# A change to a kernel

A Trainium2 kernel in Tile for eight cores. Each change is traced through the code before it is run; then its result is given, and at the end why.

## The inputs

From the reference program:

~~~python
D_MODEL = 1024
BATCH = 1
SEQ = 512
DEPTH = 2
D_MIX = D_MODEL
LRU_WIDTH = D_MIX // 2
LRU_BLOCKS = 8
LRU_BLOCK = LRU_WIDTH // LRU_BLOCKS
LRU_CONV = 4
LRU_C = 8.0
RET_HEADS = 4
RET_WIDTH = D_MIX // 4
RET_HEAD_DIM = RET_WIDTH // RET_HEADS
RET_CHUNK = 128
ROPE_BASE = 10000.0
HG_HEADS = 4
HG_WIDTH = D_MIX // 4
HG_HEAD_DIM = HG_WIDTH // HG_HEADS
HG_CHUNK = 64
IN_SPLITS = [LRU_WIDTH, LRU_WIDTH] + [RET_WIDTH] * 4 + [HG_WIDTH] * 4
IN_COLS = sum(IN_SPLITS)
D_FF = ((8 * D_MODEL // 3 + 255) // 256) * 256
FFN_CONV = 3
NORM_EPS = 1e-6
kernel_name = "hymba_style_rglru_retention_hgrn2_convffn"
_drawn_inputs = setup_float32
def setup_float32(seed: int = 0) -> dict:
    key = jax.random.key(0)
    ks = jax.random.split(key, 24)
    f32 = jnp.float32
    nrm = lambda k, shape, s: jax.random.normal(k, shape, f32) * s
    u = jax.random.uniform(ks[9], (DEPTH, LRU_WIDTH), f32, 0.9, 0.999)
    a0 = u ** (1.0 / LRU_C)
    lam = jnp.log(a0) - jnp.log1p(-a0)
    return {
        "x": nrm(ks[0], (BATCH, SEQ, D_MODEL), 1.0),
        "norm1_w": 1.0 + nrm(ks[1], (DEPTH, D_MODEL), 0.02),
        "w_in": nrm(ks[2], (DEPTH, D_MODEL, IN_COLS), D_MODEL ** -0.5),
        "lru_conv_w": nrm(ks[3], (DEPTH, LRU_CONV, LRU_WIDTH), LRU_CONV ** -0.5),
        "lru_conv_b": nrm(ks[4], (DEPTH, LRU_WIDTH), 0.01),
        "lru_wa": nrm(ks[5], (DEPTH, LRU_BLOCKS, LRU_BLOCK, LRU_BLOCK), LRU_BLOCK ** -0.5),
        "lru_ba": nrm(ks[6], (DEPTH, LRU_WIDTH), 0.01),
        "lru_wx": nrm(ks[7], (DEPTH, LRU_BLOCKS, LRU_BLOCK, LRU_BLOCK), LRU_BLOCK ** -0.5),
        "lru_bx": nrm(ks[8], (DEPTH, LRU_WIDTH), 0.01),
        "lru_lambda": lam,
        "ret_norm_w": 1.0 + nrm(ks[10], (DEPTH, RET_WIDTH), 0.02),
        "hg_lower_bounds": nrm(ks[11], (DEPTH, HG_WIDTH), 0.5),
        "hg_norm_w": 1.0 + nrm(ks[12], (DEPTH, HG_WIDTH), 0.02),
        "w_out": nrm(ks[13], (DEPTH, D_MIX, D_MODEL), D_MIX ** -0.5),
        "norm2_w": 1.0 + nrm(ks[14], (DEPTH, D_MODEL), 0.02),
        "ffn_w_up": nrm(ks[15], (DEPTH, D_MODEL, 2 * D_FF), D_MODEL ** -0.5),
        "ffn_conv_w": nrm(ks[16], (DEPTH, FFN_CONV, 2 * D_FF), FFN_CONV ** -0.5),
        "ffn_conv_b": nrm(ks[17], (DEPTH, 2 * D_FF), 0.01),
        "ffn_w_down": nrm(ks[18], (DEPTH, D_FF, D_MODEL), D_FF ** -0.5),
        "final_norm_w": 1.0 + nrm(ks[19], (D_MODEL,), 0.02),
    }
def setup_float32(seed=0):
    import zlib
    import numpy as np
    out = dict(_drawn_inputs(seed))
    spreads = {}
    factors = {'lru_ba': 64.0,
     'lru_bx': 64.0,
     'ret_norm_w': 6.514,
     'hg_lower_bounds': 2.922,
     'hg_norm_w': 6.799,
     'norm2_w': 2.776,
     'ffn_conv_b': 5.553,
     'final_norm_w': 8.037,
     'lru_conv_b': 4.355}
    for name, (base, spread) in spreads.items():
        noise = np.random.default_rng([zlib.crc32(name.encode()), seed]).standard_normal(out[name].shape)
        drawn = base * np.exp(spread * noise) if base else spread * noise
        out[name] = __import__('jax').numpy.asarray(drawn.astype(out[name].dtype))
    for name, factor in factors.items():
        out[name] = (out[name] * factor).astype(out[name].dtype)
    return out
def setup_inputs():
    return {k: jnp.asarray(v).astype(jnp.bfloat16) for k, v in setup_float32(0).items()}
~~~

## The kernel

This version passes the check below. Parts that the changes do not touch are left out, as marked.

~~~python
import numpy as np
import ml_dtypes
import concourse.bass as bass
from concourse import mybir
BF = mybir.dt.bfloat16
F32 = mybir.dt.float32
U16 = mybir.dt.uint16
A = mybir.AluOpType
AF = mybir.ActivationFunctionType
X = mybir.AxisListType.X
S = 512
HS = 256
D = 1024
DFF = 2816
FC = DFF // 8
FT = [(0, 128), (128, 128), (256, 96)]
EPS = 1e-6
GROUPS = [list(range(8))]
LEVELS = [1, 2, 4, 8, 16, 32]
GELU_C = 0.7978845608028654
EXPECT = 1500
MANUAL = {mybir.EngineType.PE, mybir.EngineType.Activation, mybir.EngineType.DVE, mybir.EngineType.Pool}
def input_shard_spec():
    eight = ("core_a", "core_b", "hbm")
    return {
        "w_out": (None, None, eight),
        "ffn_w_down": (None, eight, None),
    }
def _bf(a):
    return np.ascontiguousarray(a.astype(ml_dtypes.bfloat16))
def _rope_tables():
    inv = 10000.0 ** (-np.arange(0, 64, 2, dtype=np.float64) / 64)
    ang = np.arange(S, dtype=np.float64)[None, :] * inv[:, None]
    cos, sin = np.cos(ang), np.sin(ang)
    base = np.concatenate([cos, cos, -sin, sin], axis=0)
    out = np.zeros((4, 128, 2, S), np.float64)
    t = np.arange(S, dtype=np.float64)
    for h in range(4):
        lg = np.log1p(-(2.0 ** (-5.0 - h)))
        out[h, :, 0] = base * np.exp(t * lg)
        out[h, :, 1] = base * np.exp(-t * lg) * (64.0 ** -0.5)
    return _bf(out.reshape(4 * 128, 2 * S))
def _level_masks():
    m = np.arange(128)[:, None]
    n = np.arange(64)[None, :]
    out = np.zeros((128, len(LEVELS), 64), np.uint16)
    for i, s in enumerate(LEVELS):
        out[:, i] = ((m // (2 * s)) == (n // s)) & ((m % (2 * s)) < s)
    return out.reshape(128, -1)
def _consts():
    eye = np.eye(128)
    tri = np.triu(np.ones((128, 128)))
    stk = np.concatenate([np.eye(64), np.eye(64)], 0)
    return _bf(np.concatenate([eye, tri, np.ones((128, 128)), tri, stk], axis=1))
def kernel(tc, ins, outs):
    nc = tc.nc
    out = outs[0]
    PE, DVE, ACT, POOL, SP = nc.tensor, nc.vector, nc.scalar, nc.gpsimd, nc.sync
    c_cst = nc.inline_tensor(_consts(), name="c_cst")
    c_msk = nc.inline_tensor(_level_masks(), name="c_msk")
    c_rope = nc.inline_tensor(_rope_tables(), name="c_rope")
    with tc.sbuf_pool(name="const", bufs=1) as cp, tc.sbuf_pool(name="recv", bufs=1) as rp:
        spid = SP.partition_id()
        apid = POOL.partition_id()
        pid = nc.partition_id()
        o64 = (spid % 4) * 64
        o128 = (spid % 4) * 128
        own = spid * 128
        hbase = spid * 64 + 1024 + (spid // 4) * 768
        fg = spid * FC
        xr = cp.tile([128, 4, D], BF, name="xr")
        def load_x(i):
            SP.dma_start(out=xr[:, i, :], in_=ins["x"][0, i * 128:(i + 1) * 128, :])
        load_x(0)
        load_x(1)
        cst = cp.tile([128, 576], BF, name="cst")
        ACT.dma_start(out=cst[:], in_=c_cst[:])
        ident, pmask, ones, stk = cst[:, 0:128], cst[:, 128:512], cst[:, 256:384], cst[:, 512:576]
        ao64 = (apid % 4) * 64
        ao128 = (apid % 4) * 128
        aown = apid * 128
        nrow = cp.tile([8, 128], BF, name="nrow")
        ACT.dma_start(out=nrow[:], in_=ins["norm1_w"][0].rearrange("(k p) -> k p", p=128))
        prow = cp.tile([25, 128], BF, name="prow")
        POOL.memset(prow[:], 0.0)
        aid = ACT.partition_id()
        cid128 = (aid % 4) * 128
        ACT.dma_start(out=prow[0:8, :], in_=ins["lru_conv_w"][:, :, bass.ds(cid128, 128)].rearrange("l k c -> (l k) c"))
        wA, wL, wo1, wo2, wu, wd = [], [], [], [], [], []
        for l in range(2):
            wA.append(cp.tile([128, 8, 4, 64], BF, name=f"wA{l}"))
            wL.append(cp.tile([128, 8, 2, 128], BF, name=f"wL{l}"))
            wo1.append(cp.tile([128, 4, 128], BF, name=f"wo1{l}"))
            wo2.append(cp.tile([128, 4, 128], BF, name=f"wo2{l}"))
            wu.append(cp.tile([128, 8, 2, FC], BF, name=f"wu{l}"))
            wd.append(cp.tile([128, 3, D], BF, name=f"wd{l}"))
        frow = cp.tile([16, FC], BF, name="frow")
        xown = cp.tile([128, 4, 128], BF, name="xown")
        pc = cp.tile([128, 25], F32, name="pc")
        pn = cp.tile([128, 8], F32, name="pn")
        fp = cp.tile([128, 3, 16], F32, name="fp")
        mhalf = cp.tile([128, 4], F32, name="mhalf")
        POOL.memset(mhalf[:], -0.5)
        R = {}
        for h in range(2):
            R["y1", h] = rp.tile([128, 8, HS], BF, name=f"y1a{h}")
            R["y2", h] = rp.tile([128, 12, HS], BF, name=f"y2a{h}")
            R["m", h] = rp.tile([128, 8, 260], BF, name=f"rm{h}")
            R["d", h] = rp.tile([128, 8, HS], BF, name=f"rd{h}")
            R["n", h] = rp.tile([128, 8, 260], BF, name=f"rn{h}")
        def program(arm, cc, wp, pm, pl_, pf_, px):
            keys = [(a, l, h) for l in range(2) for a in ("y1", "y2", "m", "d", "x") for h in range(2)]
            sems = dict(zip(keys, cc.sems))
            def psm(name="psm"):
                return pm.tile([128, 512], F32, name=name, tag="m")
            def psf(name="psf"):
                return pf_.tile([128, 512], F32, name=name, tag="f")
            def psx(name="psx"):
                return px.tile([128, 512], F32, name=name, tag="x")
            def w(shape, dt, name, bufs=1, tag=None):
                return wp.tile(shape, dt, name=name, tag=tag or name, bufs=bufs)
            def load_lru(l):
                for j in range(2):
                    SP.dma_start(out=wL[l][:, :, j, :], in_=ins["w_in"][l][:, bass.ds(o128 + j * 512, 128)].rearrange("(k p) c -> p k c", p=128))
            def load_head(l, order):
                for j in order:
                    SP.dma_start(out=wA[l][:, :, j, :], in_=ins["w_in"][l][:, bass.ds(hbase + j * 256, 64)].rearrange("(k p) c -> p k c", p=128))
            def load_out(l):
                wo = ins["w_out"][l]
                SP.dma_start(out=wo1[l][:], in_=wo[0:512, :].rearrange("(k p) c -> p k c", p=128))
                SP.dma_start(out=wo2[l][0:64], in_=wo[512:768, :].rearrange("(k p) c -> p k c", p=64))
                SP.dma_start(out=wo2[l][64:128], in_=wo[768:1024, :].rearrange("(k p) c -> p k c", p=64))
            def load_ffn(l):
                u = ins["ffn_w_up"][l]
                for k0 in range(0, 8, 4):
                    for j in range(2):
                        SP.dma_start(out=wu[l][:, k0:k0 + 4, j, :],
                                     in_=u[k0 * 128:(k0 + 4) * 128, bass.ds(fg + j * DFF, FC)].rearrange("(k p) c -> p k c", p=128))
                d = ins["ffn_w_down"][l]
                for i, (r0, rn) in enumerate(FT):
                    SP.dma_start(out=wd[l][0:rn, i, :], in_=d[r0:r0 + rn, :])
            if arm == 0:
                load_lru(0)
                load_head(0, (0, 1))
# ... lines 145 to 148 left out
                POOL.memset(wbd[:], 0.0)
                for j, nm in enumerate(("lru_wa", "lru_wx")):
                    for b in range(2):
                        SP.dma_start(out=wbd[b * 64:(b + 1) * 64, :, j, b * 64:(b + 1) * 64],
                                     in_=ins[nm][:, bass.ds((spid % 4) * 2 + b, 1), :, :].rearrange("l o i j -> i (l o) j"))
                rope = w([128, 2, S], BF, "rope")
                SP.dma_start(out=rope[:], in_=c_rope[bass.ds(o128, 128), :].rearrange("p (a t) -> p a t", a=2))
            else:
                load_head(0, (1, 0, 2, 3))
                load_x(2)
                load_x(3)
                msk = w([128, len(LEVELS), 64], U16, "msk")
                SP.dma_start(out=msk[:], in_=c_msk[:].rearrange("p (a t) -> p a t", a=len(LEVELS)))
            load_out(0)
            SP.dma_start(out=xown[:], in_=ins["x"][0, :, bass.ds(own, 128)].rearrange("(i p) c -> p i c", p=128))
            for j in range(2):
                SP.dma_start(out=frow[j * 6:j * 6 + 6, :], in_=ins["ffn_conv_w"][:, :, bass.ds(fg + j * DFF, FC)].rearrange("l k c -> (l k) c"))
                SP.dma_start(out=frow[12 + j * 2:14 + j * 2, :], in_=ins["ffn_conv_b"][:, bass.ds(fg + j * DFF, FC)])
            load_ffn(0)
            def transposed_bf(tile):
                return tile[:].bitcast(BF)
            pt = psm("ppn")
            PE.transpose(transposed_bf(pt)[:, 0:8], nrow[:], ident[0:8, 0:8])
            DVE.tensor_copy(pn[:], transposed_bf(pt)[:, 0:8])
            if arm == 0:
                for r, nm in ((8, "lru_conv_b"), (10, "lru_ba"), (12, "lru_bx"), (14, "lru_lambda")):
                    POOL.dma_start(out=prow[r:r + 2, :], in_=ins[nm][:, bass.ds(ao128, 128)])
                POOL.dma_start(out=prow[23:25, 0:64], in_=ins["ret_norm_w"][:, bass.ds(ao64, 64)])
            else:
                for hh in range(2):
                    POOL.dma_start(out=prow[21:23, hh * 64:(hh + 1) * 64], in_=ins["hg_lower_bounds"][:, bass.ds(ao64, 64)])
                POOL.dma_start(out=prow[23:25, 64:128], in_=ins["hg_norm_w"][:, bass.ds(ao64, 64)])
            def chan_params():
                for r, nm in ((16, "norm1_w"), (18, "norm2_w")):
                    POOL.dma_start(out=prow[r:r + 2, :], in_=ins[nm][:, bass.ds(aown, 128)])
                POOL.dma_start(out=prow[20:21, :], in_=ins["final_norm_w"][bass.ds(aown, 128)].rearrange("(o c) -> o c", o=1))
                pt = psm("ppc")
                PE.transpose(transposed_bf(pt)[:, 0:25], prow[:], ident[0:25, 0:25])
                DVE.tensor_copy(pc[:], transposed_bf(pt)[:, 0:25])
            def ffn_params():
                for i, (r0, rn) in enumerate(FT):
                    pt = psx("pfp")
                    PE.transpose(transposed_bf(pt)[0:rn, 0:16], frow[:, r0:r0 + rn], ident[0:16, 0:16])
                    DVE.tensor_copy(fp[0:rn, i, :], transposed_bf(pt)[0:rn, 0:16])
                    if arm == 0:
                        DVE.tensor_scalar(fp[0:rn, i, 6:12], fp[0:rn, i, 6:12], 0.5, None, A.mult)
                        DVE.tensor_scalar(fp[0:rn, i, 14:16], fp[0:rn, i, 14:16], 0.5, None, A.mult)
            nwh = w([128, 2], F32, "nwh")
            if arm == 0:
                tiny = w([128, 1], F32, "tiny")
                POOL.memset(tiny[:], 1e-30)
# ... lines 200 to 203 left out
            else:
                fA = w([128, 2], F32, "fA")
                fB = w([128, 2], F32, "fB")
                kB = w([128, 2], F32, "kB")
                nkB = w([128, 2], F32, "nkB")
                hd = w([128, 1], F32, "hd")
                POOL.memset(fA[:], 0.5)
                POOL.memset(fB[:], 0.5)
                xks = []
                for h in range(2):
                    xks.append([w([128, 128], BF, f"xk{h}{i}") for i in range(7)])
            def consts():
                DVE.tensor_scalar(nwh[:], pc[:, 23:25], 0.5, None, A.mult)
                lam = pc[:, 14:16]
                if arm == 0:
                    DVE.tensor_scalar(hb[:], pc[:, 10:14], 0.5, None, A.mult)
                    DVE.tensor_scalar(t_a[:], lam, -1.0, None, A.mult)
                    DVE.tensor_tensor(t_a[:], t_a[:], lam, A.max)
                    ACT.activation(t_y[:], t_a[:], AF.Exp, scale=-1.0)
                    yield
                    DVE.tensor_scalar(t_u[:], t_y[:], 1.0, None, A.add)
                    ACT.activation(t_b[:], t_u[:], AF.Ln)
                    DVE.tensor_scalar(t_u[:], t_u[:], -1.0, None, A.add)
                    DVE.tensor_scalar(t_e[:], t_u[:], 0.0, None, A.is_equal)
                    DVE.tensor_scalar(t_u[:], t_u[:], 2.0 ** -24, None, A.max)
                    DVE.reciprocal(t_u[:], t_u[:])
                    DVE.tensor_scalar(t_a[:], lam, -1.0, 0.0, A.mult, A.max)
                    yield
                    DVE.tensor_tensor(t_b[:], t_b[:], t_u[:], A.mult)
                    DVE.tensor_tensor(t_b[:], t_b[:], t_e[:], A.add)
                    DVE.tensor_tensor(t_b[:], t_b[:], t_y[:], A.mult)
                    DVE.tensor_tensor(t_b[:], t_b[:], t_a[:], A.add)
                    DVE.tensor_scalar(chalf[:], t_b[:], -4.0, None, A.mult)
                    DVE.tensor_scalar(nchalf[:], t_b[:], 4.0, None, A.mult)
                else:
                    DVE.tensor_tensor(hd[:], pc[:, 22:23], pc[:, 21:22], A.subtract)
                    ACT.activation(hd[:], hd[:], AF.Tanh, scale=0.5)
                    DVE.tensor_scalar(fA[:, 1:2], hd[:], 0.25, 0.75, A.mult, A.add)
                    DVE.tensor_scalar(fB[:, 1:2], hd[:], -0.25, 0.25, A.mult, A.add)
                    DVE.tensor_scalar(kB[:], fB[:], 0.5, None, A.mult)
                    DVE.tensor_scalar(nkB[:], fB[:], -0.5, None, A.mult)
                    for h in range(2):
                        for t in xks[h]:
                            POOL.memset(t[:], 0.0)
                yield
            hm = {}
            hf = {}
            xres = {}
            xm = {}
            vv = {}
            qk = {}
            hprev = {}
            wq2 = {}
            for l in range(2):
                if arm == 0:
                    wq2[l] = w([128, 8, 2, 128], BF, f"wq2{l}")
            def prep_head(l):
                if arm == 0:
                    for j in range(2):
                        POOL.tensor_copy(wq2[l][:, :, j, 0:64], wA[l][:, :, j, :])
                        POOL.tensor_copy(wq2[l][:, :, j, 64:96], wA[l][:, :, j, 32:64])
                        POOL.tensor_copy(wq2[l][:, :, j, 96:128], wA[l][:, :, j, 0:32])
            def new_h(key, h):
                t = w([128, 8, 260 if h else HS], BF, f"h{key}{h}")
                return t
            def body(t, h):
                return t[:, :, 4:260] if h else t[:, :, :]
            def halo(cur, prev):
                POOL.tensor_copy(cur[:, :, 0:4], prev[:, :, 252:256])
            def rsqrt_rows(dst, ssq, inv_n, n):
                POOL.tensor_scalar(dst, ssq, inv_n, EPS, A.mult, A.add)
                POOL.tensor_tensor(dst, dst, mhalf[:, 0:n], A.pow)
            def norm0(h):
                ss = w([128, 2], F32, "ss0", 2)
                jk = w([128, D], BF, "junk0", 2, "ot")
                jk2 = w([128, D], BF, "junk1", 2, "ot")
                ACT.activation(jk[:], xr[:, 2 * h, :], AF.Square, accum_out=ss[:, 0:1])
                DVE.scalar_tensor_tensor(jk2[:], xr[:, 2 * h + 1, :], 1.0, xr[:, 2 * h + 1, :], A.mult, A.mult, accum_out=ss[:, 1:2])
                rs = w([128, 2], F32, "rs0", 2)
                rsqrt_rows(rs[:], ss[:], 1.0 / D, 2)
                dg = w([128, 2, 128], BF, "dg0", 2)
                for i in range(2):
                    DVE.tensor_scalar(dg[:, i, :], ident, rs[:, i:i + 1], None, A.mult)
                t = new_h("m", h)
                hm[0, h] = t
                b = body(t, h)
                yield
                for k in range(0, 8, 2):
                    pt = psf("pt0")
                    for kk in range(2):
                        for i in range(2):
                            PE.matmul(pt[:, kk * 256 + i * 128:kk * 256 + (i + 1) * 128], xr[:, 2 * h + i, (k + kk) * 128:(k + kk + 1) * 128], dg[:, i, :], start=True, stop=True)
                    ACT.activation(b[:, k, :], pt[:, 0:256], AF.Copy, scale=pn[:, k:k + 1])
                    DVE.tensor_scalar(b[:, k + 1, :], pt[:, 256:512], pn[:, k + 1:k + 2], None, A.mult)
                    if k == 6 and h:
                        halo(t, hm[0, 0])
                    yield
            def res0(h):
                pt = psx("ptr")
                ptb = transposed_bf(pt)
                for i in range(2):
                    PE.transpose(ptb[:, i * 128:(i + 1) * 128], xown[:, 2 * h + i, :], ident)
                xres[0, h] = w([128, HS], F32, f"xres{h}")
                DVE.tensor_copy(xres[0, h][:], ptb[:, 0:256])
            def weigh(x, wcol, h):
                snd = w([128, 260], BF, "snd", 2)
                o = 0 if h else 4
                sq = w([128, HS], BF, "sq", 2)
                ACT.activation(sq[:], x[:], AF.Square)
                DVE.tensor_scalar(snd[:, o:o + 256], x[:], wcol, None, A.mult)
                return snd, sq
            def row_sums(snd, sq, h):
                so = 256 if h else 0
                pq = psx("pq")
                for i in range(2):
                    PE.matmul(pq[:, i:i + 1], sq[:, i * 128:(i + 1) * 128], ones[:, 0:1], start=True, stop=True)
                DVE.tensor_copy(snd[:, so:so + 4].bitcast(F32), pq[:, 0:2])
            def gather(src, dst, key):
                inc = cc.remote_dma_broadcast_einops(dst, src, remote_sem=sems[key], repeat="R p f -> S p R f")
                cc.wait_inc(sems[key], inc, acquire=[dst], expected_ns=EXPECT)
            def row_scale(rcv, h):
                so = 256 if h else 0
                ssq = w([128, 2], F32, "ssq", 2)
                DVE.tensor_reduce(ssq[:], rcv[:, :, so:so + 4].bitcast(F32).rearrange("p r i -> p i r"), X, A.add)
                rs = w([128, 2], F32, "rs", 2)
                rsqrt_rows(rs[:], ssq[:], 1.0 / D, 2)
                return rs
            def norm_x(rcv, h, store, key, idx, prev, after=None):
# ... lines 332 to 335 left out
                for i in range(2):
                    DVE.tensor_scalar(dg[:, i, :], ident, rs[:, i:i + 1], None, A.mult)
                pr = psx("pr")
                PE.matmul(pr[:, 0:256], ones, dg[:].rearrange("p i c -> p (i c)"), start=True, stop=True)
                rsb = w([128, HS], BF, "rsb", 2)
# ... lines 341 to 345 left out
                def part(eng, k0, n):
                    eng.tensor_tensor(b[:, k0:k0 + n, :], rcv[:, k0:k0 + n, o:o + 256], rsb[:].unsqueeze(1).to_broadcast([128, n, HS]), A.mult)
# ... lines 348 to 357 left out
            def send_y(l, h, y1, y2):
                s1, s2 = sems["y1", l, h], sems["y2", l, h]
                dst1 = R["y1", h]
                if arm == 0:
                    cc.remote_dma_broadcast_einops(dst1[:], y1[:], remote_sem=s1, repeat="R p f -> S p R f")
                dst2 = R["y2", h]
                r = slice(arm * 64, arm * 64 + 64)
                slot = 0 if arm else 4
                inc = cc.remote_dma_broadcast_einops(dst2[r, slot:slot + 8, :], y2[r, :], remote_sem=s2, repeat="R p f -> S p R f")
                cc.wait_inc(s2, inc, acquire=[dst2[:, 4:8, :]], expected_ns=EXPECT)
                cc.wait_inc(s1, 8, acquire=[dst1[:, 0:4, :]])
            def vg(l, h):
                b = body(hm[l, h], h)
                if h == 0:
                    vv[l] = w([128, 4, 64], BF, "v", 2)
                pvg = psm("pvg")
                for i in range(2):
                    for k in range(8):
# ... lines 376 to 378 left out
                tg = w([128, 2, 64], F32, "tg", 2)
                ACT.activation(tg[:], g[:, :, 1, :], AF.Tanh, scale=0.5)
                sg = w([128, 2, 64], F32, "sg", 2)
                DVE.scalar_tensor_tensor(sg[:], tg[:], 1.0, g[:, :, 1, :], A.add, A.mult)
                return sg
            def head_norm(pov):
                oss = w([128, 2], F32, "oss", 2)
                osq = w([128, 2, 64], F32, "osq", 2)
                for i in range(2):
                    ACT.activation(osq[:, i, :], pov[:, i * 64:(i + 1) * 64], AF.Square, accum_out=oss[:, i:i + 1])
                ors = w([128, 2], F32, "ors", 2)
                rsqrt_rows(ors[:], oss[:], 1.0 / 64, 2)
                return ors
            def head_out(l, pov, sg, ors):
                yb = w([128, 2, 64], BF, "yb", 2)
                py = psm("py")
                pyb = transposed_bf(py)
                r = slice(arm * 64, arm * 64 + 64)
                for i in range(2):
                    DVE.scalar_tensor_tensor(yb[:, i, :], pov[:, i * 64:(i + 1) * 64], ors[:, i:i + 1], sg[:, i, :], A.mult, A.mult)
                    PE.transpose(pyb[r, i * 128:(i + 1) * 128], yb[:, i, :], ident)
                y2 = w([128, HS], BF, "y2", 2)
                DVE.tensor_scalar(y2[r, :], pyb[r, 0:256], nwh[r, l:l + 1], None, A.mult)
                return y2
            def mix_lru_ret(l, h):
# ... lines 404 to 407 left out
                o = 3 if h else 0
                plx = psm("plx")
                for k in range(8):
                    PE.matmul(plx[:, 0:n], wL[l][:, k, 0, :], t[:, k, lo:lo + n], start=(k == 0), stop=(k == 7))
                xc = w([128, HS], F32, "xc", 2)
                cw = pc[:, l * 4:l * 4 + 4]
                ACT.activation(xc[:], plx[:, o:o + 256], AF.Identity, scale=cw[:, 3:4], bias=pc[:, 8 + l:9 + l])
                xcb = w([128, HS], BF, "xcb", 2)
                for j in (1, 2, 3):
# ... lines 417 to 422 left out
                if h == 0:
                    qk[l] = w([64, 2, S], BF, "qk", 2)
                pq = psm("pqk")
                for j in range(2):
                    for k in range(8):
# ... lines 428 to 430 left out
                yield
                plg = psm("plg")
                for k in range(8):
                    PE.matmul(plg[:, 0:256], wL[l][:, k, 1, :], b[:, k, :], start=(k == 0), stop=(k == 7))
# ... lines 435 to 440 left out
                yield
                pg = psm("pg")
                for j in range(2):
                    PE.matmul(pg[:, j * 256:(j + 1) * 256], wbd[:, l, j, :], xcb[:], start=True, stop=True)
# ... lines 445 to 459 left out
                ACT.copy(qk[l][:, :, h * 256:(h + 1) * 256], pr[0:64, :].rearrange("p (j n) -> p j n", j=2))
                ACT.activation(g2[:], g2[:], AF.Tanh, scale=GELU_C)
                yield
                sg = vg(l, h)
# ... lines 464 to 468 left out
                n0 = h * 256
                pd = psm("pd")
                PE.matmul(pd[:, 0:256], kk[:, n0:n0 + 128], q[:, n0:n0 + 256], start=True, stop=True)
                PE.matmul(pd[:, 256:384], kk[:, n0 + 128:n0 + 256], q[:, n0 + 128:n0 + 256], start=True, stop=True)
                P = w([128, 384], BF, "P", 2)
                DVE.tensor_tensor(P[:], pd[:, 0:384], pmask, A.mult)
                if h:
                    po = psm("pof")
                    for j in range(2):
                        PE.matmul(po[:, j * 256:(j + 1) * 256], kk[:, j * 128:(j + 1) * 128], q[:, 256:512], start=True, stop=True)
# ... lines 479 to 485 left out
                yield
                pov = psm("pov")
                for i in range(2):
                    terms = [(P[:, 0:128], 2 * h)] if i == 0 else [(P[:, 128:256], 2 * h), (P[:, 256:384], 2 * h + 1)]
# ... lines 490 to 501 left out
            def mix_hgrn(l, h):
                b = body(hm[l, h], h)
                pf = psm("pf")
                def proj(dst, j):
                    for c in range(2):
                        for k in range(8):
                            PE.matmul(dst[c * 64:(c + 1) * 64, 0:128], wA[l][:, k, j, :], b[:, k, c * 128:(c + 1) * 128], start=(k == 0), stop=(k == 7))
                proj(pf, 1)
                th = w([128, 128], F32, "th", 2)
                ACT.activation(th[:], pf[:, 0:128], AF.Tanh, scale=0.5)
                G = w([128, 128], F32, "G", 2)
                DVE.tensor_scalar(G[:], th[:], fB[:, l:l + 1], fA[:, l:l + 1], A.mult, A.add)
                kk = w([128, 128], F32, "kk", 2)
                DVE.tensor_scalar(kk[:], th[:], nkB[:, l:l + 1], kB[:, l:l + 1], A.mult, A.add)
                H = w([128, 128], F32, "H", 2)
# ... lines 517 to 519 left out
                yield
                pq = psm("pqh")
                proj(pq, 0)
                tq = w([128, 128], F32, "tq", 2)
                ACT.activation(tq[:], pq[:, 0:128], AF.Tanh, scale=0.5)
                q2 = w([128, 128], F32, "q2", 2)
                DVE.scalar_tensor_tensor(q2[:], tq[:], 1.0, pq[:, 0:128], A.add, A.mult)
# ... lines 527 to 530 left out
                P = w([128, 2, 128], BF, "Ph", 2)
                def two():
                    return pl_.tile([128, 2, 512], F32, name="pl", tag="pl")
                def evac(li, pl):
                    s = 1 << li
                    nb = 64 // s
                    if s <= 32:
                        DVE.copy_predicated(
                            P[:].rearrange("p g (b t s) -> p g b t s", t=2, s=s)[:, :, :, 1, :],
                            msk[:, li, :].rearrange("p (b s) -> p b s", s=s).unsqueeze(1).to_broadcast([128, 2, nb, s]),
                            pl[:, :, 0:64].rearrange("p g (b s) -> p g b s", s=s))
                    else:
                        ACT.copy(P[0:64, :, 64:128], pl[0:64, :, 0:64])
                sg = None
                pend = None
                for li in range(-1, 7):
                    pl = two()
                    if li < 0:
                        sg = vg(l, h)
                        for c in range(2):
                            r = slice(c * 64, (c + 1) * 64)
                            PE.matmul(pl[:, c, 0:128], kb[r, :], qb[r, :], start=True, stop=True)
                        DVE.tensor_tensor(P[:], pl[:, :, 0:128], ident.unsqueeze(1).to_broadcast([128, 2, 128]), A.mult)
                        yield
                        continue
                    s = 1 << li
                    nb = 64 // s
                    def vw(t, half):
                        return t[:].rearrange("p (b t s) -> p b t s", t=2, s=s)[:, :, half, :]
# ... lines 560 to 583 left out
                for c in range(2):
                    if 2 * h + c > 0:
                        DVE.tensor_tensor(xqs[:, c, :], q2[c * 64:(c + 1) * 64, :], G[c * 64:(c + 1) * 64, :], A.mult)
                pk = psm("pkT")
                PE.transpose(transposed_bf(pk)[:, 0:128], kh[:], ident)
                kT = w([128, 128], BF, "kT", 2)
                ACT.copy(kT[:], transposed_bf(pk)[:, 0:128])
                yield
                pov = psm("pov")
                pkv = psm("pkv")
                for c in range(2):
                    t = 2 * h + c
# ... lines 596 to 611 left out
                yield
            def outp(l, h):
                pw = psx("pw")
                for r in range(4):
                    PE.matmul(pw[:, 0:256], wo1[l][:, r, :], R["y1", h][:, r, :], start=(r == 0), stop=False)
                for r in range(4):
                    PE.matmul(pw[:, 0:256], wo2[l][:, r, :], R["y2", h][:, 4 + r, :], start=False, stop=(r == 3))
                xm[h] = w([128, HS], F32, f"xm{h}")
                DVE.tensor_tensor(xm[h][:], pw[:, 0:256], xres[l, h][:], A.add)
                snd, sq = weigh(xm[h], pc[:, 18 + l:19 + l], h)
                yield
                row_sums(snd, sq, h)
                gather(snd[:].bitcast(F32), R["m", h][:].bitcast(F32), ("m", l, h))
                yield
            def ffn(l, h):
                t = hf[h]
                n = 258 if h else 256
                lo = 2 if h else 0
                o = 2 if h else 0
                aT = w([128, 3, HS], BF, "aT", 2)
                for i, (r0, rn) in enumerate(FT):
                    cv = []
                    for j in range(2):
# ... lines 635 to 637 left out
                        t0 = w([128, HS], F32, f"t0{j}", 3)
                        tap = fp[0:rn, i, j * 6 + l * 3:j * 6 + l * 3 + 3]
                        ACT.activation(t0[0:rn, :], pu[0:rn, o:o + 256], AF.Identity, scale=tap[:, 2:3], bias=fp[0:rn, i, 12 + j * 2 + l:13 + j * 2 + l])
                        for m in (1, 2):
                            d0 = 0 if h else m
                            DVE.scalar_tensor_tensor(t0[0:rn, d0:256], pu[0:rn, o + d0 - m:o + 256 - m], tap[:, 2 - m:3 - m], t0[0:rn, d0:256], A.mult, A.add)
                        cv.append(t0)
                        if j == 0:
                            g0 = w([128, HS], F32, "g0", 2)
                            yield
                    if arm == 0:
                        ACT.activation(g0[0:rn, :], cv[0][0:rn, :], AF.Tanh, scale=0.5)
                        DVE.scalar_tensor_tensor(g0[0:rn, :], g0[0:rn, :], 1.0, cv[0][0:rn, :], A.add, A.mult)
                    else:
# ... lines 652 to 669 left out
            def residual(l, h):
                ps = psx("psu")
                for r in range(8):
                    PE.matmul(ps[:, 0:256], ident, R["d", h][:, r, :], start=(r == 0), stop=(r == 7))
                t = w([128, HS], F32, f"xres{h}")
                DVE.tensor_tensor(t[:], ps[:, 0:256], xm[h][:], A.add)
                xres[l + 1, h] = t
            def send1(h):
                residual(0, h)
                snd, sq = weigh(xres[1, h], pc[:, 17:18], h)
                yield
                row_sums(snd, sq, h)
                gather(snd[:].bitcast(F32), R["n", h][:].bitcast(F32), ("x", 0, h))
                yield
            def fin_send(h):
                residual(1, h)
                snd, sq = weigh(xres[2, h], pc[:, 20:21], h)
                yield
                o, so = (0, 256) if h else (4, 0)
                row_sums(snd, sq, h)
                st = w([128, 260], BF, "sndT", 2)
                pt = psx("ptf")
                ptb = transposed_bf(pt)
                for i in range(2):
                    PE.transpose(ptb[:, i * 128:(i + 1) * 128], snd[:, o + i * 128:o + (i + 1) * 128], ident)
                ACT.copy(st[:, o:o + 256], ptb[:, 0:256])
                DVE.tensor_copy(st[:, so:so + 4].bitcast(F32), snd[:, so:so + 4].bitcast(F32))
                gather(st[:].bitcast(F32), R["n", h][:].bitcast(F32), ("x", 1, h))
                yield
            def fin_out(h):
                rcv = R["n", h]
                o = 0 if h else 4
                rs = row_scale(rcv, h)
                yield
                for i in range(2):
                    ot = w([128, 8, 128], BF, "ot", 2, "ot")
                    src = rcv[:, :, o + i * 128:o + (i + 1) * 128]
                    if i and h:
                        ACT.activation(ot[:], src, AF.Copy, scale=rs[:, i:i + 1])
                    else:
                        DVE.tensor_scalar(ot[:], src, rs[:, i:i + 1], None, A.mult)
                    r0 = (2 * h + i) * 128
                    SP.dma_start(out=out[0, r0:r0 + 128, :], in_=ot[:].rearrange("p r c -> p (r c)"))
                yield
            def load1a():
                t = hf[1]
                if arm == 0:
                    POOL.tensor_copy(wL[1][0:1, 0, :, 0:1], t[0:1, 0:2, 0:1])
                    load_lru(1)
                POOL.tensor_copy(wA[1][0:1, 0, :, 0:1], t[0:1, 0:4, 0:1])
                load_head(1, (0, 1, 2, 3))
                load_out(1)
            def load1b():
                t = hm[1, 0]
                POOL.tensor_copy(wu[1][0:1, :, :, 0:1], t[0:1, :, 0:2].rearrange("p k (a o) -> p k a o", o=1))
                POOL.tensor_copy(wd[1][0:1, :, 0:1], t[0:1, 0:3, 0:1])
                load_ffn(1)
            def once(*fns):
                for f in fns:
                    f()
                yield
            mix = mix_hgrn if arm else mix_lru_ret
            stages = {
                "nA": lambda: norm0(0), "nB": lambda: norm0(1),
                "cp": lambda: once(chan_params), "k": consts,
                "ph0": lambda: once(lambda: prep_head(0)), "ph1": lambda: once(lambda: prep_head(1)),
                "fp": lambda: once(ffn_params, lambda: res0(0), lambda: res0(1)),
                "A": lambda: mix(0, 0), "B": lambda: mix(0, 1), "C": lambda: mix(1, 0), "D": lambda: mix(1, 1),
                "oA": lambda: outp(0, 0), "oB": lambda: outp(0, 1), "oC": lambda: outp(1, 0), "oD": lambda: outp(1, 1),
                "pA": lambda: norm_x(R["m", 0], 0, hf, "f", 0, None), "pB": lambda: norm_x(R["m", 1], 1, hf, "f", 1, 0, load1a),
                "pC": lambda: norm_x(R["m", 0], 0, hf, "f", 0, None), "pD": lambda: norm_x(R["m", 1], 1, hf, "f", 1, 0),
                "qA": lambda: norm_x(R["n", 0], 0, hm, "m", (1, 0), None, load1b), "qB": lambda: norm_x(R["n", 1], 1, hm, "m", (1, 1), (1, 0)),
                "FA": lambda: ffn(0, 0), "FB": lambda: ffn(0, 1), "FC": lambda: ffn(1, 0), "FD": lambda: ffn(1, 1),
                "sA": lambda: send1(0), "sB": lambda: send1(1),
                "eA": lambda: fin_send(0), "eB": lambda: fin_send(1), "zA": lambda: fin_out(0), "zB": lambda: fin_out(1),
            }
            head = ["""nA nA cp nA nA nA ph0 A k k A k nB A nB nB A nB nB A A A B A B A fp
                       B B B B oA B oA B pA B pA pA""",
                    """nA nA cp nA nA nA ph0 k A A nB A nB A nB A nB A nB A A A A A B A B A fp
                       B B B B B oA B B oA B B B pA B pA pA"""][arm]
            mid = """FA FA FA oB FA oB FA FA FA pB FA pB FA FA pB ph1
                     FB FB FB sA FB sA FB FB FB qA FB qA FB qA FB"""
            turn = ["""C C C sB C C sB C C C C qB qB qB
                       D D oC D D oC D D pC D pC D pC FC D""",
                    """C C C C sB C C sB C C C C C C C qB qB qB
                       D D D D oC D D oC D D pC D pC D D D pC FC D"""][arm]
            last = """FC FC FC oD FC oD FC FC pD FC pD FC FC pD
                      FD FD FD eA FD eA FD FD FD zA FD zA FD FD eB eB zB zB"""
            live = {}
            with tc.manual_schedule(engines=MANUAL):
                for name in " ".join((head, mid, turn, last)).split():
                    if name not in live:
                        live[name] = stages[name]()
                    next(live[name])
            left = {k: sum(1 for _ in g) for k, g in live.items()}
            assert not any(left.values()), left
        with tc.collective(replica_groups=GROUPS, shared_outs=[t[:] for t in R.values()], sems=20) as cc:
            with tc.If(pid < 4) as cmp:
                with tc.sbuf_pool(name="w0", bufs=1) as wp, tc.psum_pool(name="m0", bufs=3) as pm, tc.psum_pool(name="f0", bufs=3) as pf_, tc.psum_pool(name="x0", bufs=2) as px:
                    program(0, cc, wp, pm, None, pf_, px)
            with cmp.Else():
                with tc.sbuf_pool(name="w1", bufs=1) as wp, tc.psum_pool(name="m1", bufs=2) as pm, tc.psum_pool(name="l1", bufs=1) as pl_, tc.psum_pool(name="f1", bufs=2) as pf_, tc.psum_pool(name="x1", bufs=2) as px:
                    program(1, cc, wp, pm, pl_, pf_, px)
~~~

## The check

Each version is built for the chip and then run in the instruction-level simulator with its race detector on. The run must end, and the outputs must be finite and agree with the reference within bounds. A version can fail by a data race, a semaphore race, a deadlock, NaN or inf, wrong values, a read of memory that it has not written, or a refusal by the build. The simulator fills memory that was never written with NaN and refuses most reads of bytes that still belong to an earlier tile. Tile gives a tile its slot at its first write; tiles of one tag take their slots in the order in which the code first writes them, while other ready work may be reordered; a deadlock over slots is found when the kernel is built. The race detector takes semaphore waits and drains, with what follows from them, as order. Queue order serves between TensorE's matmuls and transposes, except in the row-tile case below; on another engine it does not order a compute instruction's write after an earlier compute instruction's read, whatever the distance. It also counts as data races, when nothing orders them, two engines on one PSUM bank and 32-partition quadrant, reads included; two matmuls from different row tiles of one tiling mode into one bank and quadrant; and two Pool instructions in which different Q7 cores both read or both write the same 16 partitions, the cores being counted from each operand's start partition. A wait on an engine's compute instruction covers its earlier compute instructions. Most reads of SBUF or PSUM bytes last written under another tensor's name are refused, padding included.

## Change 1, to the kernel above

~~~diff
--- before.py
+++ after.py
@@ -19,7 +19,7 @@
 LEVELS = [1, 2, 4, 8, 16, 32]
 GELU_C = 0.7978845608028654
 EXPECT = 1500
-MANUAL = {mybir.EngineType.PE, mybir.EngineType.Activation, mybir.EngineType.DVE, mybir.EngineType.Pool}
+MANUAL = {mybir.EngineType.PE, mybir.EngineType.Activation, mybir.EngineType.DVE}
 def input_shard_spec():
     eight = ("core_a", "core_b", "hbm")
     return {
@@ -73,19 +73,26 @@
             SP.dma_start(out=xr[:, i, :], in_=ins["x"][0, i * 128:(i + 1) * 128, :])
         load_x(0)
         load_x(1)
+        warm = cp.tile([128, 1], F32, name="warm")
+        DVE.memset(warm[:], 0.0)
+        ACT.activation(warm[:], warm[:], AF.Tanh)
         cst = cp.tile([128, 576], BF, name="cst")
-        ACT.dma_start(out=cst[:], in_=c_cst[:])
+        SP.dma_start(out=cst[:], in_=c_cst[:])
         ident, pmask, ones, stk = cst[:, 0:128], cst[:, 128:512], cst[:, 256:384], cst[:, 512:576]
         ao64 = (apid % 4) * 64
         ao128 = (apid % 4) * 128
         aown = apid * 128
         nrow = cp.tile([8, 128], BF, name="nrow")
         ACT.dma_start(out=nrow[:], in_=ins["norm1_w"][0].rearrange("(k p) -> k p", p=128))
-        prow = cp.tile([25, 128], BF, name="prow")
-        POOL.memset(prow[:], 0.0)
-        aid = ACT.partition_id()
-        cid128 = (aid % 4) * 128
-        ACT.dma_start(out=prow[0:8, :], in_=ins["lru_conv_w"][:, :, bass.ds(cid128, 128)].rearrange("l k c -> (l k) c"))
+        prow = cp.tile([20, 128], BF, name="prow")
+        POOL.dma_start(out=prow[0:8, :], in_=ins["lru_conv_w"][:, :, bass.ds(ao128, 128)].rearrange("l k c -> (l k) c"))
+        for r, nm in ((8, "lru_conv_b"), (10, "lru_ba"), (12, "lru_bx"), (14, "lru_lambda")):
+            POOL.dma_start(out=prow[r:r + 2, :], in_=ins[nm][:, bass.ds(ao128, 128)])
+        for hh in range(2):
+            POOL.dma_start(out=prow[16:18, hh * 64:(hh + 1) * 64], in_=ins["hg_lower_bounds"][:, bass.ds(ao64, 64)])
+        POOL.dma_start(out=prow[18:20, 0:64], in_=ins["ret_norm_w"][:, bass.ds(ao64, 64)])
+        POOL.dma_start(out=prow[18:20, 64:128], in_=ins["hg_norm_w"][:, bass.ds(ao64, 64)])
+        orow = cp.tile([5, 128], BF, name="orow")
         wA, wL, wo1, wo2, wu, wd = [], [], [], [], [], []
         for l in range(2):
             wA.append(cp.tile([128, 8, 4, 64], BF, name=f"wA{l}"))
@@ -96,7 +103,8 @@
             wd.append(cp.tile([128, 3, D], BF, name=f"wd{l}"))
         frow = cp.tile([16, FC], BF, name="frow")
         xown = cp.tile([128, 4, 128], BF, name="xown")
-        pc = cp.tile([128, 25], F32, name="pc")
+        pc = cp.tile([128, 20], F32, name="pc")
+        po_ = cp.tile([128, 5], F32, name="po_")
         pn = cp.tile([128, 8], F32, name="pn")
         fp = cp.tile([128, 3, 16], F32, name="fp")
         mhalf = cp.tile([128, 4], F32, name="mhalf")
@@ -167,24 +175,14 @@
             load_ffn(0)
             def transposed_bf(tile):
                 return tile[:].bitcast(BF)
-            pt = psm("ppn")
-            PE.transpose(transposed_bf(pt)[:, 0:8], nrow[:], ident[0:8, 0:8])
-            DVE.tensor_copy(pn[:], transposed_bf(pt)[:, 0:8])
-            if arm == 0:
-                for r, nm in ((8, "lru_conv_b"), (10, "lru_ba"), (12, "lru_bx"), (14, "lru_lambda")):
-                    POOL.dma_start(out=prow[r:r + 2, :], in_=ins[nm][:, bass.ds(ao128, 128)])
-                POOL.dma_start(out=prow[23:25, 0:64], in_=ins["ret_norm_w"][:, bass.ds(ao64, 64)])
-            else:
-                for hh in range(2):
-                    POOL.dma_start(out=prow[21:23, hh * 64:(hh + 1) * 64], in_=ins["hg_lower_bounds"][:, bass.ds(ao64, 64)])
-                POOL.dma_start(out=prow[23:25, 64:128], in_=ins["hg_norm_w"][:, bass.ds(ao64, 64)])
-            def chan_params():
-                for r, nm in ((16, "norm1_w"), (18, "norm2_w")):
-                    POOL.dma_start(out=prow[r:r + 2, :], in_=ins[nm][:, bass.ds(aown, 128)])
-                POOL.dma_start(out=prow[20:21, :], in_=ins["final_norm_w"][bass.ds(aown, 128)].rearrange("(o c) -> o c", o=1))
-                pt = psm("ppc")
-                PE.transpose(transposed_bf(pt)[:, 0:25], prow[:], ident[0:25, 0:25])
-                DVE.tensor_copy(pc[:], transposed_bf(pt)[:, 0:25])
+            def own_rows():
+                for r, nm in ((0, "norm1_w"), (2, "norm2_w")):
+                    POOL.dma_start(out=orow[r:r + 2, :], in_=ins[nm][:, bass.ds(aown, 128)])
+                POOL.dma_start(out=orow[4:5, :], in_=ins["final_norm_w"][bass.ds(aown, 128)].rearrange("(o c) -> o c", o=1))
+            def to_columns(rows, cols, n):
+                pt = psx("ppc")
+                PE.transpose(transposed_bf(pt)[:, 0:n], rows[:], ident[0:n, 0:n])
+                DVE.tensor_copy(cols[:], transposed_bf(pt)[:, 0:n])
             def ffn_params():
                 for i, (r0, rn) in enumerate(FT):
                     pt = psx("pfp")
@@ -213,7 +211,7 @@
                 for h in range(2):
                     xks.append([w([128, 128], BF, f"xk{h}{i}") for i in range(7)])
             def consts():
-                DVE.tensor_scalar(nwh[:], pc[:, 23:25], 0.5, None, A.mult)
+                DVE.tensor_scalar(nwh[:], pc[:, 18:20], 0.5, None, A.mult)
                 lam = pc[:, 14:16]
                 if arm == 0:
                     DVE.tensor_scalar(hb[:], pc[:, 10:14], 0.5, None, A.mult)
@@ -236,7 +234,7 @@
                     DVE.tensor_scalar(chalf[:], t_b[:], -4.0, None, A.mult)
                     DVE.tensor_scalar(nchalf[:], t_b[:], 4.0, None, A.mult)
                 else:
-                    DVE.tensor_tensor(hd[:], pc[:, 22:23], pc[:, 21:22], A.subtract)
+                    DVE.tensor_tensor(hd[:], pc[:, 17:18], pc[:, 16:17], A.subtract)
                     ACT.activation(hd[:], hd[:], AF.Tanh, scale=0.5)
                     DVE.tensor_scalar(fA[:, 1:2], hd[:], 0.25, 0.75, A.mult, A.add)
                     DVE.tensor_scalar(fB[:, 1:2], hd[:], -0.25, 0.25, A.mult, A.add)
@@ -278,9 +276,13 @@
                 jk = w([128, D], BF, "junk0", 2, "ot")
                 jk2 = w([128, D], BF, "junk1", 2, "ot")
                 ACT.activation(jk[:], xr[:, 2 * h, :], AF.Square, accum_out=ss[:, 0:1])
-                DVE.scalar_tensor_tensor(jk2[:], xr[:, 2 * h + 1, :], 1.0, xr[:, 2 * h + 1, :], A.mult, A.mult, accum_out=ss[:, 1:2])
+                if h:
+                    ACT.activation(jk2[:], xr[:, 3, :], AF.Square, accum_out=ss[:, 1:2])
+                else:
+                    DVE.scalar_tensor_tensor(jk2[:], xr[:, 1, :], 1.0, xr[:, 1, :], A.mult, A.mult, accum_out=ss[:, 1:2])
                 rs = w([128, 2], F32, "rs0", 2)
                 rsqrt_rows(rs[:], ss[:], 1.0 / D, 2)
+                yield
                 dg = w([128, 2, 128], BF, "dg0", 2)
                 for i in range(2):
                     DVE.tensor_scalar(dg[:, i, :], ident, rs[:, i:i + 1], None, A.mult)
@@ -618,7 +620,7 @@
                     PE.matmul(pw[:, 0:256], wo2[l][:, r, :], R["y2", h][:, 4 + r, :], start=False, stop=(r == 3))
                 xm[h] = w([128, HS], F32, f"xm{h}")
                 DVE.tensor_tensor(xm[h][:], pw[:, 0:256], xres[l, h][:], A.add)
-                snd, sq = weigh(xm[h], pc[:, 18 + l:19 + l], h)
+                snd, sq = weigh(xm[h], po_[:, 2 + l:3 + l], h)
                 yield
                 row_sums(snd, sq, h)
                 gather(snd[:].bitcast(F32), R["m", h][:].bitcast(F32), ("m", l, h))
@@ -676,14 +678,14 @@
                 xres[l + 1, h] = t
             def send1(h):
                 residual(0, h)
-                snd, sq = weigh(xres[1, h], pc[:, 17:18], h)
+                snd, sq = weigh(xres[1, h], po_[:, 1:2], h)
                 yield
                 row_sums(snd, sq, h)
                 gather(snd[:].bitcast(F32), R["n", h][:].bitcast(F32), ("x", 0, h))
                 yield
             def fin_send(h):
                 residual(1, h)
-                snd, sq = weigh(xres[2, h], pc[:, 20:21], h)
+                snd, sq = weigh(xres[2, h], po_[:, 4:5], h)
                 yield
                 o, so = (0, 256) if h else (4, 0)
                 row_sums(snd, sq, h)
@@ -731,7 +733,8 @@
             mix = mix_hgrn if arm else mix_lru_ret
             stages = {
                 "nA": lambda: norm0(0), "nB": lambda: norm0(1),
-                "cp": lambda: once(chan_params), "k": consts,
+                "n1": lambda: once(lambda: to_columns(nrow, pn, 8)), "cp": lambda: once(lambda: to_columns(prow, pc, 20)),
+                "or": lambda: once(own_rows), "oc": lambda: once(lambda: to_columns(orow, po_, 5)), "k": consts,
                 "ph0": lambda: once(lambda: prep_head(0)), "ph1": lambda: once(lambda: prep_head(1)),
                 "fp": lambda: once(ffn_params, lambda: res0(0), lambda: res0(1)),
                 "A": lambda: mix(0, 0), "B": lambda: mix(0, 1), "C": lambda: mix(1, 0), "D": lambda: mix(1, 1),
@@ -743,9 +746,9 @@
                 "sA": lambda: send1(0), "sB": lambda: send1(1),
                 "eA": lambda: fin_send(0), "eB": lambda: fin_send(1), "zA": lambda: fin_out(0), "zB": lambda: fin_out(1),
             }
-            head = ["""nA nA cp nA nA nA ph0 A k k A k nB A nB nB A nB nB A A A B A B A fp
-                       B B B B oA B oA B pA B pA pA""",
-                    """nA nA cp nA nA nA ph0 k A A nB A nB A nB A nB A nB A A A A A B A B A fp
+            head = ["""nA n1 nA or cp nA nA nA nA ph0 k nB A k nB A k A A nB nB A A nB nB A B A A
+                       B fp oc B B oA B B oA B B pA B pA pA""",
+                    """nA n1 nA or cp nA nA nA nA ph0 k A nB A nB A nB A nB A nB A nB A A A A A B A B A fp oc
                        B B B B B oA B B oA B B B pA B pA pA"""][arm]
             mid = """FA FA FA oB FA oB FA FA FA pB FA pB FA FA pB ph1
                      FB FB FB sA FB sA FB FB FB qA FB qA FB qA FB"""
@@ -760,7 +763,7 @@
                 for name in " ".join((head, mid, turn, last)).split():
                     if name not in live:
                         live[name] = stages[name]()
-                    next(live[name])
+                    assert next(live[name], 1) is None, name
             left = {k: sum(1 for _ in g) for k, g in live.items()}
             assert not any(left.values()), left
         with tc.collective(replica_groups=GROUPS, shared_outs=[t[:] for t in R.values()], sems=20) as cc:
~~~

### Trace

1. The hunks in order.
- `MANUAL` loses `Pool`.
- `warm` is added, with a DVE memset and an ACT Tanh on it. `cst` moves from the ACT queue to SP.
- `prow` shrinks from 25 to 20 rows, loses its memset, and is filled by Pool DMAs before the branch. `orow` [5,128] is new.
- `pc` has 20 columns and `po_` [128,5] is new.
- `ppn` and `chan_params` give way to `own_rows` and `to_columns`, whose PSUM tile is now tag `x` instead of `m`.
- `consts` reads columns 18:20 and 17/16.
- `norm0` uses ACT for the second square when `h` is 1, and has one more yield.
- `outp`, `send1` and `fin_send` read `po_`.
- Stages `n1`, `or`, `oc` are added, the head lists are rewritten, and `next` is wrapped in an assert.

2. Is every byte of `prow` written before the transpose now that `POOL.memset(prow[:], 0.0)` is gone? Rows 0:8 take `lru_conv_w` (2 layers by 4 taps, 128 columns). Rows 8, 10, 12, 14 take two rows each of 128 columns. Rows 16:18 take columns 0:64 for `hh=0` and 64:128 for `hh=1`. Rows 18:20 take 0:64 from `ret_norm_w` and 64:128 from `hg_norm_w`. That covers 20 x 128 with nothing unwritten, and both arms load all of it. The memset's ordering wait also goes, but it protected only DMAs that wrote over zeros.

3. Does `orow` have a gap? `(0,"norm1_w")` fills 0:2, `(2,"norm2_w")` fills 2:4, and `final_norm_w` fills row 4. All five rows carry 128 columns. The register `aown` comes from `apid` on Pool, and the DMAs are issued from Pool.

4. Are the column indices consistent? Conv taps sit at `l*4`, bias at 8+l, ba/bx at 10:14, lambda at 14:16, all as before. Lower bounds at 16 and 17 are subtracted as 17 minus 16, formerly 22 minus 21. The head norm at 18:20 is indexed by `nwh[r, l:l + 1]`. In `po_`, `2 + l` is norm2, column 1 is norm1 of layer 1, and column 4 is the final norm. No read of the old 20 to 24 range remains in the printed lines; the unprinted ones cannot be checked.

5. Is the transpose with `n=5` legal? It writes bf16 into a bank viewed as bf16. The Trainium skill's PSUM page says a 2-byte transpose fills 4-byte words in pairs and that an odd count zeroes the half-word after the last element. That is column 5, while `tensor_copy` reads 0:5. For `n=8` and `n=20` the count is even. The output starts at the bank's first byte, each pair is an aligned word, and a bf16 read by DVE from PSUM is allowed.

6. Could `to_columns` exhaust tag `x`? Both arms give it two slots. Each `ppc` is written by PE, read once by DVE and freed. `n1` and `cp` are separate stages, so at most two are pending, and their DVE readers need only the transposes. `fp` then takes five `x` tiles in turn, each read at once by DVE, and `oc` a further one. No holder waits for a later `x` tile.

7. Does any stage read a column before it is written in program order? `pn` comes from `n1`, emitted after the first `nA`; the reading loop starts with the third `nA`. `pc` comes from `cp`, before `k`. `po_` comes from `oc`, before the first `oA` in both arms, as does `xres` from `fp`. In arm 0 the third `k` follows the second `A`: `chalf` is written there. The gate matmuls `pg` follow two printed yields in `mix_lru_ret`, so their trip is the third or later, after that `k`. The lines that read `chalf` are left out, so this rests on the gate position.

8. Do generator lengths fit? `norm0` now yields once after the row scale, once after `new_h`, and four times in the loop: six. Each arm lists six `nA` and six `nB`. `consts` yields three times in arm 0, with three `k` listed, and once in arm 1, with one. Arm 1 lists `A` thirteen times, and its `C` entries in `turn` total 4+2+7 = 13, so the same generator fits. For arm 0 the yields of `mix_lru_ret` are partly left out, so its length cannot be counted from the body. A surplus or missing trip there would trip an assert at build time, which stays a residual risk.

9. Are the `norm0` tiles safe? `jk` and `jk2` share tag `ot` with two slots; for `h=1` both are written by ACT after the `h=0` writers, whose engines Tile orders. `ss` columns 0 and 1 are written by separate accumulations and read by Pool through `rsqrt_rows`. The ACT accumulator into an fp32 [128,1] slice has the same form as the first square.

10. Does dropping Pool from `MANUAL` remove an order that something needed? Data dependencies are still tracked, so `rsqrt_rows`, `halo`, `prep_head` and the `load1a` copies wait for their producers. PE, ACT and DVE keep the program's order. The printed Pool compute operands start at partition 0, so their 16-partition shares fall on the same Q7 cores; `norm_x` is partly left out. Whether `cc.wait_inc` sits on Pool and could move before its send is not printed, and the Trainium skill does not say. No printed line shows such a move.

11. Are `warm` and `cst` ordered? `warm` is memset by DVE before ACT reads it in place, a tracked dependency, and 4 bytes per partition costs nothing. `cst` is a plain SP copy, and readers wait for its completion.

12. Weighing: operand legality, coverage, column maps and slot use close on the printed lines. Remaining doubts are the freed Pool order and the arm 0 trip counts. The riskiest new access is the transpose of `prow` without its zero fill, closed by the two-half DMAs of rows 16:20. The forecast is a pass.

Verdict before the run: it passes the check (chance of passing: 71 in 100).

### Result

The version passed the check.

## Why change 1 passed

A near version read memory that it had not written, or went out of bounds:

~~~text
concourse.bass_interp.WorkerFailure: Worker process crashed during simulation: 1 (exit code 1), 2 (exit code 1), 3 (exit code 1), 4 (exit code 1), 5 (exit code 1), 6 (exit code 1), 7 (exit code 1), 8 (exit code 1)
Worker 1 raised RuntimeError: Attempt to read data for sbuf tensor po__147 (id: 27) accessed memory that's uninitialized
(The other workers' errors are in this exception's `raised`, and on stderr.)
~~~

From that version to this one:

~~~diff
--- before.py
+++ after.py
@@ -748,7 +748,7 @@
             }
             head = ["""nA n1 nA or cp nA nA nA nA ph0 k nB A k nB A k A A nB nB A A nB nB A B A A
-                       B fp B B oA B B oA oc B B pA B pA pA""",
-                    """nA n1 nA or cp nA nA nA nA ph0 k A nB A nB A nB A nB A nB A nB A A A A A B A B A fp
-                       B B B B B oA B B oc oA B B B pA B pA pA"""][arm]
+                       B fp oc B B oA B B oA B B pA B pA pA""",
+                    """nA n1 nA or cp nA nA nA nA ph0 k A nB A nB A nB A nB A nB A nB A A A A A B A B A fp oc
+                       B B B B B oA B B oA B B B pA B pA pA"""][arm]
             mid = """FA FA FA oB FA oB FA FA FA pB FA pB FA FA pB ph1
                      FB FB FB sA FB sA FB FB FB qA FB qA FB qA FB"""
~~~

The easy place to break was the new split of the parameter columns. `po_` gets its only write in stage `oc`, through `DVE.tensor_copy(cols[:], ...)` in `to_columns`. Its first reader is the first trip of `outp`: `weigh(xm[h], po_[:, 2 + l:3 + l], h)` stands before that generator's first `yield`, so `oc` must come before the first `oA`, not merely before the second.

The passing lists have `B fp oc B B oA` in arm 0 and `fp oc` followed by five `B` and `oA` in arm 1. The near version had `oA B B oA oc` and `oA B B oc oA`: in both arms the first `oA` reads `po_` before any write. Its message names `po__147` as uninitialized, and workers 1 to 8 all crashed. The reader is likely the DVE multiply in `weigh`; the message does not name the instruction. DVE is in `MANUAL`, so its order follows the lists.

The deciding rule comes from the check and the message: most reads of never-written bytes are refused, that of `po_` here included. Tile can only make a read wait for a write that the code issues before it. The other new tables hold too: DMAs fill all 20 rows of `prow` and all 5 of `orow`, and `n1` and `cp` precede their readers in the printed lines. A chip run of the near version: not run.

The trace in hindsight. The forecast was right. Step 7 decided it: `po_` is filled by `oc` before the first `oA` in both arms. Step 12 names `prow` as the riskiest access, whereas the near run broke on `po_`.

Step 2 is false in "it protected only DMAs that wrote over zeros": the old transpose also read memset bytes, since in arm 0 no DMA filled rows 21:23.

Step 8 is right that the arm 0 length cannot be counted from the body, but it missed that the lists give it: in arm 0 `A`, `B`, `C` and `D` each appear nine times, `C` and `D` in lists the change leaves alone.

Step 10's doubt about `cc.wait_inc` closes: by default it executes nothing and sits on no engine. The pass settles the trip counts. Steps 7 and 10 leaned on left-out lines.

To carry over. When a parameter table is split and its fill becomes a separately listed stage, find in each generator that reads it the first trip that does, counting its `yield`s, and check in every arm's list that the fill comes before that trip.
